# A change to a kernel

A Trainium2 kernel in raw Bass. Each change is traced through the code before it is run; then its result is given, and at the end why.

## The inputs

From the reference program:

~~~python
D_MODEL = 1024
BATCH = 1
SEQ = 1024
DEPTH = 1
CHUNK = 64
QUERY_BLOCK = 128
FOX_HEAD_DIM = 64
N_FOX_HEADS = (D_MODEL // 2) // FOX_HEAD_DIM
D_FOX = N_FOX_HEADS * FOX_HEAD_DIM
GDN_HEAD_DIM = 128
N_GDN_HEADS = (D_MODEL // 2) // GDN_HEAD_DIM
D_GDN = N_GDN_HEADS * GDN_HEAD_DIM
D_MIX = D_FOX + D_GDN
CONV_K = 4
D_FF = 4 * D_MODEL
EPS = 1e-6
PROJ_SIZES = (D_FOX, D_FOX, D_FOX, N_FOX_HEADS, D_GDN, D_GDN, D_GDN, N_GDN_HEADS, N_GDN_HEADS, D_GDN)
D_PROJ = sum(PROJ_SIZES)
kernel_name = "fox_gdn_hymba_sandwich_block"
_drawn_inputs = setup_inputs
def setup_inputs(seed: int = 0) -> dict:
    key = jax.random.key(seed)
    ks = jax.random.split(key, 16)
    f32 = jnp.float32
    def gain(k, n):
        return 1.0 + 0.1 * jax.random.normal(k, (n,), f32)
    x = jax.random.normal(ks[0], (BATCH, SEQ, D_MODEL), f32)
    pre_mix_norm = gain(ks[1], D_MODEL)
    w_in = jax.random.normal(ks[2], (D_MODEL, D_PROJ), f32) * D_MODEL ** -0.5
    fox_f_bias = 3.0 + 0.5 * jax.random.normal(ks[3], (N_FOX_HEADS,), f32)
    fox_out_norm = gain(ks[4], FOX_HEAD_DIM)
    gdn_conv_w = jax.random.normal(ks[5], (CONV_K, 3 * D_GDN), f32) * CONV_K ** -0.5
    gdn_a_log = jnp.log(jax.random.uniform(ks[6], (N_GDN_HEADS,), f32, 1.0, 16.0))
    dt = jnp.exp(jax.random.uniform(ks[7], (N_GDN_HEADS,), f32, np.log(1e-3), np.log(1e-1)))
    gdn_dt_bias = dt + jnp.log(-jnp.expm1(-dt))
    gdn_out_norm = gain(ks[8], GDN_HEAD_DIM)
    w_out = jax.random.normal(ks[9], (D_MIX, D_MODEL), f32) * D_MIX ** -0.5
    post_mix_norm = gain(ks[10], D_MODEL)
    pre_mlp_norm = gain(ks[11], D_MODEL)
    w_up = jax.random.normal(ks[12], (D_MODEL, D_FF), f32) * D_MODEL ** -0.5
    w_down = jax.random.normal(ks[13], (D_FF, D_MODEL), f32) * D_FF ** -0.5
    post_mlp_norm = gain(ks[14], D_MODEL)
    return {"x": x, "pre_mix_norm": pre_mix_norm, "w_in": w_in, "fox_f_bias": fox_f_bias,
            "fox_out_norm": fox_out_norm, "gdn_conv_w": gdn_conv_w, "gdn_a_log": gdn_a_log,
            "gdn_dt_bias": gdn_dt_bias, "gdn_out_norm": gdn_out_norm, "w_out": w_out,
            "post_mix_norm": post_mix_norm, "pre_mlp_norm": pre_mlp_norm, "w_up": w_up,
            "w_down": w_down, "post_mlp_norm": post_mlp_norm}
def setup_inputs(seed=0):
    import zlib
    import numpy as np
    out = dict(_drawn_inputs(seed))
    spreads = {}
    factors = {}
    for name, (base, spread) in spreads.items():
        noise = np.random.default_rng([zlib.crc32(name.encode()), seed]).standard_normal(out[name].shape)
        drawn = base * np.exp(spread * noise) if base else spread * noise
        out[name] = __import__('jax').numpy.asarray(drawn.astype(out[name].dtype))
    for name, factor in factors.items():
        out[name] = (out[name] * factor).astype(out[name].dtype)
    return out
~~~

## The kernel

This version passes the check below. Parts that the changes do not touch are left out, as marked.

~~~python
# ... lines 1 to 4 stand in the diff
F32R = mybir.dt.float32r
BF16 = mybir.dt.bfloat16
ALU = mybir.AluOpType
ACT = mybir.ActivationFunctionType
AX_X = mybir.AxisListType.X
P = 128
SEQ = 1024
D = 1024
# ... lines 13 to 19 left out
FOX_HEADS, FOX_DIM = 8, 64
GDN_HEADS, GDN_DIM = 4, 128
D_GDN = GDN_HEADS * GDN_DIM
D_FOX = FOX_HEADS * FOX_DIM
TAPS = 4
# ... lines 25 to 27 left out
FQ, FK, FV, FF = 0, D_FOX, 2 * D_FOX, 3 * D_FOX
GQ = FF + FOX_HEADS
GK, GV = GQ + D_GDN, GQ + 2 * D_GDN
GB = GQ + 3 * D_GDN
GA = GB + GDN_HEADS
GZ = GA + GDN_HEADS
# ... lines 34 to 39 left out
PAIR_KINDS = [("FV", 0), ("GZ", 0), ("GQ", 0), ("FQ", 0), ("GK", 0), ("FK", 0), ("GV", 0),
              ("FV", 2), ("GQ", 2), ("GZ", 2), ("GK", 2), ("FQ", 2), ("GV", 2), ("FK", 2)]
NPAIR = len(PAIR_KINDS)
CONV_KIND = {"GQ": 0, "GK": 1, "GV": 2}
def pair_is_conv(f):
    return PAIR_KINDS[f][0] in CONV_KIND
CONV_PAIRS = [f for f in range(NPAIR) if pair_is_conv(f)]
PAIR_OF = {(kind, h + side): f for f, (kind, h) in enumerate(PAIR_KINDS) for side in range(2)}
ROW_CUM, ROW_BETA, ROW_G, ROW_REST = 0, 32, 64, 96
BETA, MINUS_G, G_EXP, G_REST = range(4)
HT = NT // 2
IDENT, DECAY_MASK, LEVEL_MASK = 0, 1, 2
# ... lines 52 to 68 left out
ACT_READS = ("fv", "z", "knT", "qnT", "qdT", "kbT", "X", "W")
# ... lines 70 to 77 left out
PHASE, LAST_PHASE, FOX_START = 90.0, 34.0, 8.0
PLAN = {"pe": [], "act": [], "dve": [], "pool": [], "sp": []}
def at(engine, time, *item):
    PLAN[engine].append((time, item))
def plan_prep(p):
    steps = ([("fv", g, 0) for g in range(2)] if p == 0 else []) + HEAD_PREP
    names = [(p,) + s for s in steps] + [(p + 1, "fv", g, 0) for g in range(2) if p + 1 < GDN_HEADS]
    for n, name in enumerate(names):
        t = p * PHASE + (n + 0.5) * PHASE / len(names)
        h, what, g, lev = name
        at("pe", t, "fill", name)
        if what in ("k", "q"):
            at("act", t + 0.7, "square", name)
            at("dve", t + 1.4, "mean", name)
            at("pool", t + 1.9, "power", name)
            at("dve", t + 3.2, "scale", name)
# ... lines 94 to 104 stand in the diff
            at("pool", t + 1.5, "level", (h, g, 0))
# ... lines 106 to 110 left out
        if what in ("v", "z", "k", "q", "fv") and g == 1 and h + 1 < GDN_HEADS:
# ... lines 112 to 140 left out
def plan_fox():
    total, share = sum(fox_weight(i) for i in range(NFT)), 0.87
    starts, done = [], 0.0
    for i in range(NFT + 2):
        part = done / total
# ... lines 146 to 153 stand in the diff
        n, qb = divmod(i, NT)
        at("pool", b - 3.0, "queries", i)
        at("pe", b, "scores", i)
        at("dve", b + 0.6 + 0.07 * nk, "max", i)
        at("act", b + 1.6 + 0.2 * nk, "exp", i)
# ... lines 159 to 188 left out
ORDER = {engine: [item for _, item in sorted(items, key=lambda x: x[0])] for engine, items in PLAN.items()}
def numbered_of(engine, *kinds):
    return numbered([item for item in ORDER[engine] if item[0] in kinds])
FILLS = [item[1] for item in ORDER["pe"] if item[0] == "fill"]
FILL = numbered(FILLS)
# ... lines 194 to 203 left out
def norms_of(t):
    return max(count for (_, (_, tile)), count in NORM.items() if tile == t)
IN_PRE = 2
IN_BEFORE = [(0, 1), (1, 1), (0, 2), (1, 2)]
def in_turns(f):
    return (6, 7, 5, 4, 3) if f < IN_PRE else (1, 6, 7, 5, 2, 4, 3)
# ... lines 210 to 216 stand in the diff
        return ("A", "X", "B", "A")[IN_BEFORE.index((f, i))]
    return {1: "A", 2: "B"}.get(i, i)
IN_RING_BEFORE, _user = {}, {}
for _n in IN_SPLIT_ORDER:
    IN_RING_BEFORE[_n] = _user.get(in_ring_of(*_n))
    _user[in_ring_of(*_n)] = _n
def in_splits_after(f, i):
    if f + 1 == NPAIR:
        return ()
    count, target = IN_SPLIT[(0, 3)], 0
    for g in range(f + 1):
        for j in in_turns(g):
            count = max(count, target)
# ... lines 230 to 236 left out
CONV_SHARE = ((0, 2), (2, 4), (4, 6), (6, 8), (8, 10), (10, 11), (11, 12))
def conv_count(f, done):
    return len(CONV_OPS) * CONV_PAIRS.index(f) + done
def stores_of(f):
    return 32 * (f // 2 + 1)
# ... lines 242 to 245 left out
def build(nc, x, pre_mix_norm, w_in, fox_f_bias, fox_out_norm, gdn_conv_w, gdn_a_log,
# ... lines 247 to 253 left out
    with ExitStack() as ctx:
# ... lines 255 to 257 left out
        def banks(first, count=1):
            return ps[:, first * 512:(first + count) * 512]
        def placed(name, at, shape, dt=F32):
            return nc.alloc_sbuf_tensor_at(name, shape, dt, offset=at)
# ... lines 262 to 264 left out
        ident = const[:, IDENT, :]
        gates_all = placed("gates_all", 143616, [P, 4, GDN_HEADS, NT])
        conv_all = placed("conv_all", 144128, [P, TAPS * 3 * GDN_HEADS])
# ... lines 268 to 280 left out
        conv_rows = placed("conv_rows", 146880, [TAPS * 3 * GDN_HEADS, P])
# ... lines 282 to 288 left out
        gate_y = placed("gate_y", 131328, [P, SEQ])
        gate_u = placed("gate_u", 110848, [P, SEQ])
        gate_rows = gate_u
# ... lines 292 to 316 left out
        kk_raw = placed("kk_raw", 24704, [P, SEQ])
# ... lines 318 to 320 left out
        kd = [placed(f"kd{s}", at, [P, NT, P]) for s, at in enumerate(SET_AT)]
        qdT = [placed(f"qdT{s}", at + 4096, [P, NT, P]) for s, at in enumerate(SET_AT)]
        a_t = [placed(f"a_t{s}", at + 8192, [P, NT, P]) for s, at in enumerate(SET_AT)]
        w_all = [placed(f"w_all{s}", at + 12288, [P, NT, P]) for s, at in enumerate(SET_AT)]
# ... lines 325 to 330 stand in the diff
        probs_t = [placed(f"probs_t{s}", 135296 + 2048 * s, [P, 4, P]) for s in range(2)]
        q_hi = [placed(f"q_hi{s}", 139392 + 512 * s, [P, P], F32R) for s in range(2)]
        q_lo = [placed(f"q_lo{s}", 140416 + 512 * s, [P, P], F32R) for s in range(2)]
        state = placed("state", 141440, [P, P])
        v_new = placed("v_new", 141952, [P, P])
# ... lines 336 to 349 left out
# ... lines 350 to 356 stand in the diff
# ... lines 357 to 369 left out
        turned_ps = banks(4)
        fills = [banks(1), banks(2), banks(3)]
        scan_ps, fox_s, fox_t, fox_o = banks(0), banks(4, 2), banks(6), banks(7)
# ... lines 373 to 382 left out
        def conv_tap(f, s, tap):
# ... lines 384 to 389 stand in the diff
# ... lines 390 to 395 left out
        params_loaded = sem("params_loaded")
# ... lines 397 to 416 left out
        gate_act = sem("gate_act")
        gate_dve = sem("gate_dve")
        gate_turned = sem("gate_turned")
        conv_ready = sem("conv_ready")
        gates_copied = sem("gates_copied")
        gates_exp = sem("gates_exp")
        stored = sem("stored")
# ... lines 424 to 426 left out
        i_s_ready = sem("i_s_ready")
        i_hi_ready = sem("i_hi_ready")
        i_lo_ready = sem("i_lo_ready")
        i_done = sem("i_done")
        i_p1_copied = sem("i_p1_copied")
        i_c11_copied = sem("i_c11_copied")
        i_step = sem("i_step")
# ... lines 434 to 436 left out
        proj_stored = [sem(f"proj_stored{s}") for s in range(2)]
# ... lines 438 to 444 left out
        filled = sem("filled")
# ... lines 446 to 448 left out
        scan_v = sem("scan_v")
# ... lines 450 to 453 left out
        k_hi_ready = sem("k_hi_ready")
        k_lo_ready = sem("k_lo_ready")
# ... lines 456 to 463 left out
        fox_pv = sem("fox_pv")
# ... lines 465 to 468 left out
        tail_mean = sem("tail_mean")
# ... lines 470 to 474 left out
        def after(eng, f, i):
            eng.wait_ge(i_done, IN_UP[(f, i)])
# ... lines 477 to 479 left out
        PARAM_LOADS = 9
# ... lines 481 to 484 left out
        for _f in range(NPAIR):
# ... lines 486 to 499 left out
        def i_s_count(f, i):
            return 4 * f + I_S_ORDER.index(i) + 1
# ... lines 502 to 585 left out
        o_square = sem("o_square")
# ... lines 587 to 634 left out
        UP, SPLIT = numbered(UP_ORDER), numbered(SPLIT_ORDER)
# ... lines 636 to 722 left out
        def _(sp):
# ... lines 724 to 731 left out
            def load_i_top(f):
                sp.dma_start(i_top[f % 2][:, :, :], i_columns(f, 0)).then_inc(top_loaded[f % 2], 16)
            def load_i_bot(f):
                sp.dma_start(i_bot[f % 2][:, :, :], i_columns(f, 1)).then_inc(bot_loaded[f % 2], 16)
# ... lines 736 to 765 left out
            def store_pair(f):
                kind, h = PAIR_KINDS[f]
                for s in range(2):
                    if kind == "FV" or kind == "FK":
                        sp.wait_ge(i_step, in_c(f, "c12"))
                        sp.wait_ge(i_c11_copied, f + 1)
                        src = side(f, s)[:, HALO:HALO + SEQ]
                    else:
# ... lines 774 to 794 stand in the diff
                wait_projected(sp, "G" + kind.upper(), h)
                dst = c_raw[kind] if h else c_first[kind]
                sp.dma_start(dst[:, :], proj_dram[h, KIND_ROW["G" + kind.upper()], :, :]).then_inc(c_loaded[kind], 16)
            def load_v_fox(h):
                if h >= 1:
                    sp.wait_ge(filled, FILL[(h - 1, "fv", 1, 0)])
                wait_projected(sp, "FV", h)
                sp.dma_start((v_fox if h else v_fox_first)[:, :], proj_dram[h, KIND_ROW["FV"], :, :]).then_inc(v_fox_loaded, 16)
# ... lines 803 to 833 left out
            def load_w_out(c):
# ... lines 835 to 837 left out
# ... lines 838 to 862 stand in the diff
# ... lines 863 to 865 left out
                elif what == "fv":
# ... lines 867 to 986 left out
        def _(act):
# ... lines 988 to 1025 left out
            def p1_out(f):
                after(act, f, 1)
                if f >= 3:
                    act.wait_ge(i_step, in_c(f - 3, "u2"))
                elif f == 2:
                    act.wait_ge(gate_dve, 4)
                    act.wait_ge(gate_act, 5)
                nc.scalar.activation(i_p1[f % 3][:, :], i_bank(f, "a"), ACT.Copy).then_inc(i_p1_copied, 1)
# ... lines 1034 to 1041 left out
            def c11_out(f):
                after(act, f, 2)
                side_free(f)
                nc.scalar.activation(o_top[f % 2][:, tokens(0)], i_bank(f, "a"), ACT.Copy).then_inc(i_c11_copied, 1)
# ... lines 1046 to 1114 left out
            def gates(n):
# ... lines 1116 to 1118 left out
                elif n == 1:
                    act.wait_ge(gate_act, 1)
                    nc.scalar.activation(gate_u[:, :], gate_u[:, :], ACT.Exp, scale=-1.0).then_inc(gate_act, 1)
                elif n == 2:
                    nc.scalar.activation(row_a[:, 1:2], row_a[:, 0:1], ACT.Exp).then_inc(gate_act, 1)
                    act.wait_ge(gate_act, 2)
                    nc.scalar.activation(gate_u[:, :], gate_u[:, :], ACT.Ln, bias=1.0).then_inc(gate_act, 1)
            def gates_out(half):
                act.wait_ge(gate_turned, 2 + half)
# ... lines 1128 to 1168 stand in the diff
                    act.wait_ge(state_ready, (p - 1) * (NCHUNK + 1))
                last = decay[:, :, :].rearrange("p t d -> p (t d)")[:, CHUNK - 1::CHUNK]
                nc.scalar.activation(g_last[p % 2][:, :], last, ACT.Exp).then_inc(act_prep, 1)
            def decay_out(p):
                act.wait_ge(pool_prep, POOL_PREP[("decay", p)])
                for t in range(NT):
                    done = nc.scalar.activation(decay[:, t, :], decay[:, t, :], ACT.Exp, bias=gates_all[:, MINUS_G, p, t:t + 1])
                done.then_inc(act_prep, 1)
# ... lines 1177 to 1182 stand in the diff
                nc.scalar.activation((kn if what == "k" else qn)[:, :, :], bank4(FILL[name] - 1), ACT.Square).then_inc(act_prep, 1)
            def read(name):
                p, what, g, _ = name
                s, four = p % 2, slice(4 * g, 4 * g + 4)
# ... lines 1187 to 1192 stand in the diff
                    act.wait_ge(fox_pv, last_chunk(16 * (p - 1) - 1) + 1)
                nc.scalar.activation(dst, bank4(FILL[name] - 1), ACT.Copy).then_inc(act_prep, 1)
            def p_chunk(i, c):
                n = FOX_CHUNK[(i, c)]
                nb = min(4, FOX_TILES[i][2] + 1 - 4 * c)
                act.wait_ge(fox_turned, n + 1)
                if n >= 2:
                    act.wait_ge(fox_pv, n - 1)
                nc.scalar.activation(probs_t[0][:, 0:nb, :], fox_t[:, 0:nb * P].rearrange("p (t d) -> p t d", t=nb), ACT.Copy).then_inc(pt_act, 1)
            def fox_exps(i):
# ... lines 1203 to 1205 left out
                if n >= 2 and qb % HT == 0:
                    act.wait_ge(tail_mean, MEAN[("fox", n - 2, qb // HT)])
                nc.scalar.activation(probs[i % 2][:, 0:nk], probs[i % 2][:, 0:nk], ACT.Exp, bias=row_min[:, i % 2:i % 2 + 1], scale=-1.0,
                                     accum_out=row_sum[:, n % 2, qb:qb + 1]).then_inc(fox_exp, 1)
# ... lines 1210 to 1215 stand in the diff
                nc.scalar.activation(sq_fox[:, :], fox_o[:, 0:FOX_DIM], ACT.Square, accum_out=fox_ss[:, hh, qb:qb + 1]).then_inc(fox_read, 1)
            def o_out(h, c):
                n = h * NCHUNK + c
                act.wait_ge(state_ready, h * (NCHUNK + 1) + c + 2)
                nc.scalar.activation(mixed_gdn(c // HT, h)[:, c % HT, :], scan_ps[:, 2 * P:3 * P], ACT.Copy).then_inc(o_read, 1)
            def gdn_square(h, c):
# ... lines 1222 to 1229 left out
            def w_hi_part(c):
                act.wait_ge(group_loaded[NT + c], 16)
                if c == 0:
# ... lines 1233 to 1262 stand in the diff
                if t >= 2:
                    act.wait_ge(out_done, t - 1)
                nc.scalar.activation(m_hi[t % 2][:, :, :], mixed_banks(t).rearrange("p (k m) -> p k m", k=KT), ACT.Copy).then_inc(m_hi_ready, 1)
# ... lines 1266 to 1460 left out
        def _(dve):
# ... lines 1462 to 1474 left out
            def i_lo(f, i):
                r = in_ring_of(f, i)
                dve.wait_ge(i_hi_ready, IN_SPLIT[(f, i)])
                nc.vector.tensor_tensor(i_ring_lo[r][:, :, :], i_weights(f, i), i_ring_hi[r][:, :, :].bitcast(F32), ALU.subtract).then_inc(i_lo_ready, 1)
# ... lines 1479 to 1550 left out
            def gates_out(half):
                dve.wait_ge(gate_turned, 2 + half)
                cols = slice(half * HT, (half + 1) * HT)
                nc.vector.tensor_copy(gates_all[:, BETA, :, cols], turned_gates(ROW_BETA)).then_inc(gates_copied, 1)
                nc.vector.tensor_scalar(gates_all[:, MINUS_G, :, cols], turned_gates(ROW_G), -1.0, None, ALU.mult).then_inc(gates_copied, 1)
            def c_out(f, i):
# ... lines 1557 to 1579 left out
            def conv(f, a, b):
                for op in range(a, b):
# ... lines 1582 to 1585 left out
                    if tap > 1:
# ... lines 1587 to 1613 stand in the diff
                dve.wait_ge(act_prep, ACT_PREP[("square", name)])
                nc.vector.tensor_reduce(sums[:, which, :], tile[:, :, :], AX_X, ALU.add).then_inc(norm_sum, 1)
                dve.wait_ge(norm_sum, NORM_SUM[("mean", name)])
                nc.vector.tensor_scalar(means[:, which, :], sums[:, which, :], EPS, None, ALU.add).then_inc(dve_prep, 1)
            def norm_scale(name):
                p, what, g, _ = name
                which, tile = (0, kn) if what == "k" else (1, qn)
                dve.wait_ge(pool_prep, POOL_PREP[("power", name)])
                nc.vector.scalar_tensor_tensor(out=tile[:, :, :], in0=bank4(FILL[name] - 1), scalar=1.0 if what == "k" else GDN_DIM ** -0.5,
                                               in1=wide(powers[:, which, :], P), op0=ALU.mult, op1=ALU.mult).then_inc(dve_prep, 1)
            def k_beta(name):
                p, _, g, _ = name
# ... lines 1626 to 1631 stand in the diff
                s, four = p % 2, slice(4 * g, 4 * g + 4)
# ... lines 1633 to 1638 stand in the diff
                    dst = n_low[:, g, :, :] if what == "N" else a_t[s][:, four, :]
                    nc.vector.tensor_tensor(dst, src, decay[:, four, :], ALU.mult).then_inc(dve_prep, 1)
                elif what == "M0":
                    nc.vector.tensor_tensor(t_inv[:, g, :, :], stacked(ident, 4), src, ALU.subtract).then_inc(dve_prep, 1)
                elif what == "TX":
                    nc.vector.tensor_tensor(t_inv[:, g, :, :], t_inv[:, g, :, :], src, ALU.subtract).then_inc(dve_prep, 1)
# ... lines 1645 to 1650 left out
            def p_chunk(i, c):
                n = FOX_CHUNK[(i, c)]
                nb = min(4, FOX_TILES[i][2] + 1 - 4 * c)
                dve.wait_ge(fox_turned, n + 1)
                if n >= 2:
                    dve.wait_ge(fox_pv, n - 1)
                nc.vector.tensor_copy(probs_t[1][:, 0:nb, :], fox_t[:, 0:nb * P].rearrange("p (t d) -> p t d", t=nb)).then_inc(pt_dve, 1)
            def fox_scores(i):
# ... lines 1659 to 1667 left out
            def scan_v_new(h, c):
                dve.wait_ge(scan_v, h * NCHUNK + c + 1)
                nc.vector.tensor_tensor(v_new[:, :], u_all[h % 2][:, c, :], scan_ps[:, 0:P], ALU.subtract).then_inc(v_new_ready, 1)
            def scan_state(h, c):
                dve.wait_ge(scan_done, h * NCHUNK + c + 1)
                dve.wait_ge(state_ready, h * (NCHUNK + 1) + c + 1)
                nc.vector.scalar_tensor_tensor(out=state[:, :], in0=state[:, :], scalar=g_last[h % 2][:, c:c + 1],
                                               in1=scan_ps[:, P:2 * P], op0=ALU.mult, op1=ALU.add).then_inc(state_ready, 1)
            def state_zero(h):
                if h >= 1:
                    dve.wait_ge(state_ready, h * (NCHUNK + 1))
                nc.vector.memset(state[:, :], 0.0).then_inc(state_ready, 1)
            def mean(tail):
# ... lines 1681 to 1691 left out
            def fox_norm(n, qb):
# ... lines 1693 to 1698 left out
            def gdn_norm(h, c):
                dve.wait_ge(tail_power, TAIL[("gdn", h, c // HT)])
                dve.wait_ge(z_normed, h + 1)
# ... lines 1702 to 1735 stand in the diff
                nc.vector.tensor_tensor(m_lo[t % 2][:, :, :], mixed_banks(t).rearrange("p (k m) -> p k m", k=KT), m_hi[t % 2][:, :, :].bitcast(F32),
                                        ALU.subtract).then_inc(m_lo_ready, 1)
            def h2_lo_part(t):
                dve.wait_ge(h2_raw_ready, t + 1)
                cols = slice(t * P, (t + 1) * P)
                nc.vector.tensor_tensor(ba_lo[:, :, cols], banks(6, 2).rearrange("p (k m) -> p k m", k=KT), ba_hi[:, :, cols].bitcast(F32),
                                        ALU.subtract).then_inc(h2_lo_ready, 1)
# ... lines 1743 to 2149 left out
        def _(pe):
# ... lines 2151 to 2203 left out
            def turn_gates(half):
# ... lines 2205 to 2224 left out
            in_up(1, 2)
            pe.wait_ge(gate_w_lo_ready, 1)
            pe.wait_ge(x_lo, NT - 1)
            left = [(0, i_ba_hi[:, 0:HK, :], i_ba_lo[:, 0:HK, :]), (HK, i_ba_hi[:, HK:KT, :], i_ba_lo[:, HK:KT, :])]
# ... lines 2229 to 2244 stand in the diff
                last.then_inc(filled, 1)
            def four_turned(f, src):
                for i in range(4):
                    last = nc.tensor.transpose(bank(f)[:, i * P:(i + 1) * P], src(i), ident)
                last.then_inc(filled, 1)
            def prep(name):
# ... lines 2251 to 2258 left out
                f = FILL[name] - 1
# ... lines 2260 to 2267 stand in the diff
                        pe.wait_ge(v_fox_loaded, 16 * (p + 1))
# ... lines 2269 to 2319 left out
            def scores(i):
                n, qb = i // NT, i % NT
                pe.wait_ge(q_ready, i + 1)
                if qb == 0:
# ... lines 2324 to 2336 stand in the diff
                pe.wait_ge(pt_act if n % 2 == 0 else pt_dve, n // 2 + 1)
            def turn(i, c):
# ... lines 2339 to 2346 left out
            def times_v(i, c):
# ... lines 2348 to 2358 left out
            def scan_first(h, c):
# ... lines 2360 to 2363 left out
                if c == 0:
                    pe.wait_ge(act_prep, ACT_PREP[("read", (h, "W", 1, 0))])
                    pe.wait_ge(dve_prep, DVE_PREP[("read", (h, "U", 1, 0))])
                nc.tensor.matmul(scan_ps[:, 0:P], w_all[s][:, c, :], state[:, :], start=True, stop=True).then_inc(scan_v, 1)
            def scan_second(h, c):
                s = h % 2
                pe.wait_ge(v_new_ready, h * NCHUNK + c + 1)
# ... lines 2371 to 2390 stand in the diff
# ... lines 2391 to 2545 left out
    args.append(nc.dram_tensor("gate_dram", (FOX_HEADS + GDN_HEADS, SEQ), F32, kind="Internal").ap())
# ... lines 2547 to 2550 left out
~~~

## The check

Each version is built for the chip and then run in the instruction-level simulator with its race detector on. The run must end, and the outputs must be finite and agree with the reference within bounds. A version can fail by a data race, a semaphore race, a deadlock, NaN or inf, wrong values, a read of memory that it has not written, or a refusal by the build. The simulator fills memory that was never written with NaN and refuses most reads of bytes that still belong to an earlier tile.

## Change 1, to the kernel above

~~~diff
--- before.py
+++ after.py
@@ -1,4 +1,5 @@
 from contextlib import ExitStack
+import itertools
 import concourse.bass as bass
 from concourse import mybir
 F32 = mybir.dt.float32
@@ -94,11 +95,11 @@
             if what == "k":
                 at("dve", t + 3.9, "kb", name)
         else:
-            at("act" if what in ACT_READS else "dve", t + 0.7, "read", name)
+            at("act" if what in ACT_READS else "dve", t + (2.6 if (h, what, g) == (0, "v", 0) else 0.7), "read", name)
         if what == "k" and g == 0:
-            at("act", t + 0.1, "gl", h)
-            at("pool", t + 0.2, "decay", h)
-            at("act", t + 5.0, "decay", h)
+            at("act", t + (3.7 if h == 0 else 0.1), "gl", h)
+            at("pool", t + (4.9 if h == 0 else 0.2), "decay", h)
+            at("act", t + (5.8 if h == 0 else 5.0), "decay", h)
         if what in ("knT", "kbT", "qnT"):
             at("pool", t + 0.8, {"knT": "kd", "kbT": "kbg", "qnT": "qd"}[what], name)
         elif what == "N":
@@ -146,8 +147,8 @@
         starts.append(FOX_START + part / share * (GDN_HEADS * PHASE - FOX_START) if part < share
                       else GDN_HEADS * PHASE + (part - share) / (1 - share) * LAST_PHASE)
         done += fox_weight(i) if i < NFT else 2.5
-    at("act", FOX_START - 4.0, "k_hi", 0)
-    at("dve", FOX_START - 2.6, "k_lo", 0)
+    at("act", 0.0, "k_hi", 0)
+    at("dve", 0.0, "k_lo", 0)
     for i in range(NFT):
         b, nxt, end = starts[i], starts[i + 1], starts[i + 2]
         nk = FOX_TILES[i][2] + 1
@@ -210,7 +211,7 @@
 IN_SPLIT_ORDER, IN_UP_ORDER = list(IN_BEFORE), list(IN_BEFORE)
 for _f in range(NPAIR):
     IN_SPLIT_ORDER += [(_f, i) for i in in_turns(_f)]
-    IN_UP_ORDER += [(_f, i) for i in ((1, 6, 2, 7, 5, 4, 3) if _f == NPAIR - 1 else in_turns(_f))]
+    IN_UP_ORDER += [(_f, i) for i in ((1, 6, 5, 7, 2, 4, 3) if _f == NPAIR - 1 else in_turns(_f))]
 IN_UP, IN_SPLIT = numbered(IN_UP_ORDER), numbered(IN_SPLIT_ORDER)
 def in_ring_of(f, i):
     if (f, i) in IN_BEFORE:
@@ -325,6 +326,7 @@
         u_all = [placed(f"u_all{s}", at + 16384, [P, NT, P]) for s, at in enumerate(SET_AT)]
         z_tok = [placed(f"z_tok{s}", at + 20480, [P, NT, P]) for s, at in enumerate(SET_AT)]
         mixed_half = [placed(f"mixed_half{s}", at, [P, HT, D]) for s, at in enumerate((94336, 147392))]
+        k_first = placed("k_first", 159680, [P, SEQ], F32R)
         k_split = [placed(f"k_split{s}", 110720 + 4096 * s, [P, SEQ], F32R) for s in range(2)]
         cum_row = [placed(f"cum_row{s}", at, [P, SEQ]) for s, at in enumerate((123008, 118912))]
         probs = [placed(f"probs{s}", 127104 + 4096 * s, [P, SEQ]) for s in range(2)]
@@ -350,7 +352,7 @@
         wait_holder = placed("wait_holder", 146272, [P, 1])
         c_raw = {"z": placed("c_raw_z", 163776, [P, SEQ]), "v": placed("c_raw_v", 167872, [P, SEQ]),
                  "k": placed("c_raw_k", 180160, [P, SEQ]), "q": placed("c_raw_q", 184256, [P, SEQ])}
-        c_first = {"z": c_raw["z"], "v": c_raw["v"], "k": placed("c_first_k", 20608, [P, SEQ]), "q": placed("c_first_q", 73856, [P, SEQ])}
+        c_first = {"z": c_raw["z"], "v": placed("c_first_v", 147392, [P, SEQ]), "k": placed("c_first_k", 20608, [P, SEQ]), "q": c_raw["q"]}
         v_fox_first = placed("v_fox_first", 28800, [P, SEQ])
         v_fox = placed("v_fox", 171968, [P, SEQ])
         decay = placed("decay", 176064, [P, NT, P])
@@ -384,6 +386,8 @@
             kind, h = PAIR_KINDS[f]
             col = (tap * 3 + CONV_KIND[kind]) * GDN_HEADS + h + s
             return conv_all[:, col:col + 1]
+        def k_parts(n):
+            return k_split[n % 2] if n else k_first
         def mixed_fox(half, h):
             return mixed_half[half][:, :, h * P:(h + 1) * P]
         def mixed_gdn(half, h):
@@ -774,21 +778,6 @@
                         sp.wait_ge(post_done, POST[(f, s)])
                         src = conv_y[s][:, :] if pair_is_conv(f) else side(f, s)[:, HALO:HALO + SEQ]
                     sp.dma_start(proj_dram[h + s, KIND_ROW[kind], :, :], src).then_inc(proj_stored[f % 2], 16)
-            for f in range(NPAIR):
-                if f + 2 < NPAIR:
-                    sp.wait_ge(i_s_ready, i_s_count(f, 3))
-                    sp.wait_ge(i_lo_ready, IN_SPLIT[(f, 4)])
-                    load_i_top(f + 2)
-                    load_i_bot(f + 2)
-                if f >= 2 and pair_is_conv(f - 2):
-                    store_pair(f - 2)
-                if f >= 1 and not pair_is_conv(f - 1):
-                    store_pair(f - 1)
-                if f == 2:
-                    sp.wait_ge(gate_dve, 5)
-                    sp.dma_start(gate_dram[0:FOX_HEADS, :], gate_rows[ROW_CUM:ROW_CUM + FOX_HEADS, :]).then_inc(stored, 16)
-                    sp.dma_start(gate_dram[FOX_HEADS:FOX_HEADS + GDN_HEADS, :], gate_rows[ROW_G:ROW_G + GDN_HEADS, :]).then_inc(stored, 16)
-            sp.wait_ge(stored, 32)
             def load_c(kind, h):
                 if h >= 1:
                     sp.wait_ge(filled, FILL[(h - 1, kind, 1, 0)])
@@ -838,25 +827,43 @@
                 if c >= 7:
                     sp.wait_ge(w_out_lo, c - 6)
                 sp.dma_start(w_out_raw[c % 7][:, :, :], w_out_k[:, :, c * P:(c + 1) * P]).then_inc(group_loaded[NT + c], 16)
+            for f in range(NPAIR):
+                if f + 2 < NPAIR:
+                    sp.wait_ge(i_s_ready, i_s_count(f, 3))
+                    sp.wait_ge(i_lo_ready, IN_SPLIT[(f, 4)])
+                    load_i_top(f + 2)
+                    load_i_bot(f + 2)
+                if f == NPAIR - 1:
+                    sp.wait_ge(i_s_ready, i_s_count(f - 1, 3))
+                    sp.wait_ge(i_lo_ready, IN_SPLIT[(f - 1, 4)])
+                    load_c("k", 0)
+                    load_v_fox(0)
+                if f >= 2 and pair_is_conv(f - 2):
+                    store_pair(f - 2)
+                if f >= 1 and not pair_is_conv(f - 1):
+                    store_pair(f - 1)
+                if f == 2:
+                    sp.wait_ge(gate_dve, 5)
+                    sp.dma_start(gate_dram[0:FOX_HEADS, :], gate_rows[ROW_CUM:ROW_CUM + FOX_HEADS, :]).then_inc(stored, 16)
+                    sp.dma_start(gate_dram[FOX_HEADS:FOX_HEADS + GDN_HEADS, :], gate_rows[ROW_G:ROW_G + GDN_HEADS, :]).then_inc(stored, 16)
+            sp.wait_ge(stored, 32)
             sp.wait_ge(i_lo_ready, len(IN_SPLIT_ORDER))
             sp.wait_ge(i_s_ready, 4 * NPAIR)
-            load_c("k", 0)
             load_kk(0)
-            load_v_fox(0)
             after(sp, NPAIR - 1, 1)
             load_q2(0)
             after(sp, NPAIR - 1, 6)
+            load_c("v", 0)
             load_cum(0)
-            after(sp, NPAIR - 1, 2)
+            after(sp, NPAIR - 1, 5)
             load_c("q", 0)
             after(sp, NPAIR - 1, 7)
             load_g_row(0)
             store_pair(NPAIR - 2)
-            load_c("v", 0)
+            load_c("z", 0)
             store_pair(NPAIR - 1)
-            load_c("z", 0)
+            after(sp, NPAIR - 1, 2)
             load_fox(1)
-            after(sp, NPAIR - 1, 5)
             for item in ORDER["sp"]:
                 what, n = item[1:]
                 if what == "fox":
@@ -1128,41 +1135,13 @@
                 act.wait_ge(gates_copied, 2 * half + 2)
                 for kind, row in ((G_EXP, ROW_G), (G_REST, ROW_REST)):
                     nc.scalar.activation(gates_all[:, kind, :, half * HT:(half + 1) * HT], turned_gates(row), ACT.Exp).then_inc(gates_exp, 1)
-            for f in range(NPAIR):
-                for n, i in enumerate(in_turns(f)):
-                    if i == 1:
-                        p1_out(f)
-                    elif i == 2:
-                        c11_out(f)
-                    for g, j in in_splits_after(f, i):
-                        i_hi(g, j)
-                    if f == 0:
-                        gates(n)
-                    if f == 1 and n == 2:
-                        act.wait_ge(gate_dve, 4)
-                        nc.scalar.activation(gate_rows[ROW_BETA:ROW_BETA + GDN_HEADS, :], gate_y[ROW_BETA:ROW_BETA + GDN_HEADS, :], ACT.Exp,
-                                             scale=-1.0).then_inc(gate_act, 1)
-                    if f == 2 and n in (1, 4):
-                        gates_out(n // 4)
-                    if f >= 1 and pair_is_conv(f - 1):
-                        if n < 2:
-                            tap0(f - 1, n)
-                        elif n == 4:
-                            post(f - 1, 0)
-                    elif f >= 1 and PAIR_KINDS[f - 1][0] in ("GZ", "FQ") and n < 2:
-                        post(f - 1, n)
-                    if f >= 2 and n == 0 and pair_is_conv(f - 2):
-                        post(f - 2, 1)
-                    if f == NPAIR - 1 and n == 6:
-                        post(f - 1, 1)
             def k_hi(n):
                 act.wait_ge(kk_loaded, 32 * (n + 1))
-                if n >= 2:
+                if n >= 3:
                     act.wait_ge(fox_scored, NT * (n - 1))
                 elif n == 0:
-                    for s in range(2):
-                        act.wait_ge(proj_stored[s], stores_of(NPAIR - 2 + s))
-                nc.scalar.activation(k_split[n % 2][:, :], kk_raw[:, :], ACT.Copy).then_inc(k_hi_ready, 1)
+                    after(act, NPAIR - 1, 6)
+                nc.scalar.activation(k_parts(n)[:, :], kk_raw[:, :], ACT.Copy).then_inc(k_hi_ready, 1)
             def g_last_out(p):
                 act.wait_ge(g_row_loaded, 16 * (p + 1))
                 if p >= 2:
@@ -1177,6 +1156,8 @@
             def square(name):
                 p, what, g, _ = name
                 act.wait_ge(filled, FILL[name])
+                if p == 0 and g == 0:
+                    after(act, NPAIR - 1, 5)
                 if g == 1 or p >= 1:
                     before = (p, {"k": "knT", "q": "qnT"}[what], 0, 0) if g == 1 else (p - 1, {"k": "knT", "q": "qnT"}[what], 1, 0)
                     act.wait_ge(pool_prep, POOL_PREP[("kd" if what == "k" else "qd", before)])
@@ -1187,6 +1168,8 @@
                 dst = {"fv": v_tok[s][:, four, :], "z": z_tok[s][:, four, :], "knT": knT[:, :, :], "qnT": qnT[:, :, :], "kbT": kbT[:, :, :],
                        "qdT": qdT[s][:, four, :], "X": xb[:, g, :, :], "W": w_all[s][:, four, :]}[what]
                 act.wait_ge(filled, FILL[name])
+                if what == "fv" and g == 0 and p == 0:
+                    act.wait_ge(i_lo_ready, len(IN_SPLIT_ORDER))
                 if what == "z" and g == 0 and p >= 2:
                     act.wait_ge(mixed_ready, NORM[("gdn", (p - 2, NT - 1))])
                 if what == "fv" and g == 0 and p >= 2:
@@ -1210,6 +1193,11 @@
             def fox_out(i):
                 h, hh, qb = FOX_TILES[i]
                 act.wait_ge(fox_pv, last_chunk(i) + 1)
+                if i == 0:
+                    for s in range(2):
+                        act.wait_ge(proj_stored[s], stores_of(NPAIR - 2 + s))
+                if i == HT:
+                    act.wait_ge(filled, FILL[(0, "v", 1, 0)])
                 nc.scalar.activation(mixed_fox(qb // HT, h)[:, qb % HT, hh * FOX_DIM:(hh + 1) * FOX_DIM], fox_o[:, 0:FOX_DIM], ACT.Copy)
                 if i >= 1:
                     act.wait_ge(fox_read, i)
@@ -1233,30 +1221,62 @@
                     act.wait_ge(filled, len(FILLS))
                     act.wait_ge(dve_prep, DVE_PREP[("read", (GDN_HEADS - 1, "U", 1, 0))])
                 nc.scalar.activation(big_hi[:, :, c * P:(c + 1) * P], w_out_raw[c % 7][:, :, :], ACT.Copy).then_inc(w_out_hi, 1)
-            for item in ORDER["act"]:
-                kind, n = item[:2]
-                if kind == "square":
-                    square(n)
-                elif kind == "read":
-                    read(n)
-                elif kind == "gl":
-                    g_last_out(n)
-                elif kind == "decay":
-                    decay_out(n)
-                elif kind == "exp":
-                    fox_exps(n)
-                elif kind == "copy":
-                    p_chunk(n, item[2])
-                elif kind == "out":
-                    fox_out(n)
-                elif kind == "o":
-                    o_out(n, item[2])
-                elif kind == "o_square":
-                    gdn_square(n, item[2])
-                elif kind == "k_hi":
-                    k_hi(n)
-                else:
-                    w_hi_part(n)
+            heads = iter(ORDER["act"])
+            def take(count):
+                for item in itertools.islice(heads, count):
+                    kind, n = item[:2]
+                    if kind == "square":
+                        square(n)
+                    elif kind == "read":
+                        read(n)
+                    elif kind == "gl":
+                        g_last_out(n)
+                    elif kind == "decay":
+                        decay_out(n)
+                    elif kind == "exp":
+                        fox_exps(n)
+                    elif kind == "copy":
+                        p_chunk(n, item[2])
+                    elif kind == "out":
+                        fox_out(n)
+                    elif kind == "o":
+                        o_out(n, item[2])
+                    elif kind == "o_square":
+                        gdn_square(n, item[2])
+                    elif kind == "k_hi":
+                        k_hi(n)
+                    else:
+                        w_hi_part(n)
+            for f in range(NPAIR):
+                for n, i in enumerate(in_turns(f)):
+                    if i == 1:
+                        p1_out(f)
+                    elif i == 2:
+                        c11_out(f)
+                    for g, j in in_splits_after(f, i):
+                        i_hi(g, j)
+                    if f == 0:
+                        gates(n)
+                    if f == 1 and n == 2:
+                        act.wait_ge(gate_dve, 4)
+                        nc.scalar.activation(gate_rows[ROW_BETA:ROW_BETA + GDN_HEADS, :], gate_y[ROW_BETA:ROW_BETA + GDN_HEADS, :], ACT.Exp,
+                                             scale=-1.0).then_inc(gate_act, 1)
+                    if f == 2 and n in (1, 4):
+                        gates_out(n // 4)
+                    if f == NPAIR - 1:
+                        take({1: 1, 3: 3, 6: 1}.get(n, 0))
+                    if f >= 1 and pair_is_conv(f - 1):
+                        if n < 2:
+                            tap0(f - 1, n)
+                        elif n == 4:
+                            post(f - 1, 0)
+                    elif f >= 1 and PAIR_KINDS[f - 1][0] in ("GZ", "FQ") and n < 2:
+                        post(f - 1, n)
+                    if f >= 2 and n == 0 and pair_is_conv(f - 2):
+                        post(f - 2, 1)
+                    if f == NPAIR - 1 and n == 6:
+                        post(f - 1, 1)
+            take(None)
             heads_over(act)
             def m_hi_part(t):
                 act.wait_ge(m_turned, t + 1)
@@ -1587,27 +1607,10 @@
                         dve.wait_ge(conv_step, conv_count(f, op))
                     nc.vector.scalar_tensor_tensor(out=dst, in0=side(f, s)[:, n * HALF + tap:(n + 1) * HALF + tap], scalar=conv_tap(f, s, tap),
                                                    in1=dst, op0=ALU.mult, op1=ALU.add).then_inc(conv_step, 1)
-            for f in range(NPAIR):
-                for n, i in enumerate(in_turns(f)):
-                    if i > 2:
-                        c_out(f, i)
-                    for g, j in in_splits_after(f, i):
-                        i_lo(g, j)
-                    if f == 0 and n >= 3:
-                        gates(n - 3)
-                    if f == 1 and n < 3:
-                        gates(n + 2)
-                    if f == 1 and n == 0:
-                        dve.wait_ge(gate_turned, 1)
-                        nc.vector.tensor_copy(conv_all[:, :], turned_ps[:, 0:TAPS * 3 * GDN_HEADS]).then_inc(conv_ready, 1)
-                    if f == 2 and n in (1, 4):
-                        gates_out(n // 4)
-                    if f >= 1 and pair_is_conv(f - 1):
-                        conv(f - 1, *CONV_SHARE[n])
             def k_lo(n):
                 dve.wait_ge(k_hi_ready, n + 1)
                 lower = slice(FOX_DIM, 2 * FOX_DIM)
-                nc.vector.tensor_tensor(k_split[n % 2][lower, :], kk_raw[lower, :], k_split[n % 2][lower, :].bitcast(F32), ALU.subtract).then_inc(k_lo_ready, 1)
+                nc.vector.tensor_tensor(k_parts(n)[lower, :], kk_raw[lower, :], k_parts(n)[lower, :].bitcast(F32), ALU.subtract).then_inc(k_lo_ready, 1)
             def norm_mean(name):
                 p, what, g, _ = name
                 which, tile = (0, kn) if what == "k" else (1, qn)
@@ -1626,6 +1629,8 @@
                 dve.wait_ge(dve_prep, DVE_PREP[("scale", name)])
                 if p >= 1:
                     dve.wait_ge(filled, FILL[(p - 1, "W", g, 0)])
+                elif g == 0:
+                    after(dve, NPAIR - 1, 4)
                 nc.vector.tensor_tensor(kbg[:, g, :, :], kn[:, :, :], wide(gates_all[:, BETA, p, 4 * g:4 * g + 4], P), ALU.mult).then_inc(dve_prep, 1)
             def read(name):
                 p, what, g, lev = name
@@ -1633,6 +1638,8 @@
                 src = bank4(FILL[name] - 1)
                 dve.wait_ge(filled, FILL[name])
                 if what == "v":
+                    if p == 0 and g == 0:
+                        after(dve, NPAIR - 1, 4)
                     nc.vector.tensor_tensor(vb[:, g, :, :], src, wide(gates_all[:, BETA, p, four], P), ALU.mult).then_inc(dve_prep, 1)
                 elif what in ("N", "A"):
                     dve.wait_ge(act_prep, ACT_PREP[("decay", p)])
@@ -1702,34 +1709,58 @@
                 o = mixed_gdn(c // HT, h)[:, c % HT, :]
                 nc.vector.scalar_tensor_tensor(out=o, in0=o, scalar=gdn_ms[:, c:c + 1], in1=z_tok[h % 2][:, c, :],
                                                op0=ALU.mult, op1=ALU.mult).then_inc(mixed_ready, 1)
-            for item in ORDER["dve"]:
-                kind, n = item[:2]
-                if kind == "mean":
-                    norm_mean(n)
-                elif kind == "scale":
-                    norm_scale(n)
-                elif kind == "kb":
-                    k_beta(n)
-                elif kind == "read":
-                    read(n)
-                elif kind == "max":
-                    fox_scores(n)
-                elif kind == "copy":
-                    p_chunk(n, item[2])
-                elif kind == "k_lo":
-                    k_lo(n)
-                elif kind == "zero":
-                    state_zero(n)
-                elif kind == "v_new":
-                    scan_v_new(n, item[2])
-                elif kind == "state":
-                    scan_state(n, item[2])
-                elif kind == "tail_mean":
-                    mean(n)
-                elif n == "fox":
-                    fox_norm(*item[2])
-                else:
-                    gdn_norm(*item[2])
+            heads = iter(ORDER["dve"])
+            def take(count):
+                for item in itertools.islice(heads, count):
+                    kind, n = item[:2]
+                    if kind == "mean":
+                        norm_mean(n)
+                    elif kind == "scale":
+                        norm_scale(n)
+                    elif kind == "kb":
+                        k_beta(n)
+                    elif kind == "read":
+                        read(n)
+                    elif kind == "max":
+                        fox_scores(n)
+                    elif kind == "copy":
+                        p_chunk(n, item[2])
+                    elif kind == "k_lo":
+                        k_lo(n)
+                    elif kind == "zero":
+                        state_zero(n)
+                    elif kind == "v_new":
+                        scan_v_new(n, item[2])
+                    elif kind == "state":
+                        scan_state(n, item[2])
+                    elif kind == "tail_mean":
+                        mean(n)
+                    elif n == "fox":
+                        fox_norm(*item[2])
+                    else:
+                        gdn_norm(*item[2])
+            for f in range(NPAIR):
+                for n, i in enumerate(in_turns(f)):
+                    if i > 2:
+                        c_out(f, i)
+                    for g, j in in_splits_after(f, i):
+                        i_lo(g, j)
+                    if f == 0 and n >= 3:
+                        gates(n - 3)
+                    if f == 1 and n < 3:
+                        gates(n + 2)
+                    if f == 1 and n == 0:
+                        dve.wait_ge(gate_turned, 1)
+                        nc.vector.tensor_copy(conv_all[:, :], turned_ps[:, 0:TAPS * 3 * GDN_HEADS]).then_inc(conv_ready, 1)
+                    if f == 2 and n in (1, 4):
+                        gates_out(n // 4)
+                    if f == NPAIR - 1:
+                        take({2: 1, 4: 1, 5: 2}.get(n, 0))
+                    if f >= 1 and pair_is_conv(f - 1):
+                        conv(f - 1, *CONV_SHARE[n])
+                    if f == NPAIR - 1 and n == 4:
+                        take(1)
+            take(None)
             heads_over(dve)
             def m_lo_part(t):
                 dve.wait_ge(m_hi_ready, t + 1)
@@ -2229,16 +2260,6 @@
             gate_products(0, left)
             pe.wait_ge(x_bt_lo, I_BT[(3, 1)])
             gate_products(1, [left[0], (0, i_bt_hi[5][:, :, :], i_bt_lo[5][:, :, :]), (HK, i_bt_hi[3][:, :, :], i_bt_lo[3][:, :, :])])
-            for f, i in IN_UP_ORDER[len(IN_BEFORE):]:
-                if (f, i) == (1, 6):
-                    pe.wait_ge(params_loaded, 16 * PARAM_LOADS)
-                    pe.wait_ge(i_c11_copied, 2)
-                    nc.tensor.transpose(turned_ps[:, 0:TAPS * 3 * GDN_HEADS], conv_rows[:, :], ident[0:TAPS * 3 * GDN_HEADS, 0:TAPS * 3 * GDN_HEADS]).then_inc(gate_turned, 1)
-                if (f, i) == (2, 1):
-                    turn_gates(0)
-                if (f, i) == (2, 2):
-                    turn_gates(1)
-                in_up(f, i)
             def four_products(f, lhs, rhs):
                 for i in range(4):
                     last = nc.tensor.matmul(bank(f)[:, i * P:(i + 1) * P], lhs(i), rhs(i), start=True, stop=True)
@@ -2260,8 +2281,8 @@
                 if f >= NFILL_BANKS:
                     wait_read(pe, FILLS[f - NFILL_BANKS])
                 else:
-                    pe.wait_ge(i_c11_copied, NPAIR)
-                    pe.wait_ge(i_step, 5 * NPAIR)
+                    pe.wait_ge(i_c11_copied, NPAIR - 1)
+                    pe.wait_ge(i_step, 5 * (NPAIR - 1))
                 tok = [slice((4 * g + i) * P, (4 * g + i + 1) * P) for i in range(4)]
                 if what == "fv":
                     if g == 0:
@@ -2324,13 +2345,15 @@
                     pe.wait_ge(k_lo_ready, n + 1)
                 if i == 0:
                     pe.wait_ge(masks_ready, 2)
+                    pe.wait_ge(i_c11_copied, NPAIR)
+                    pe.wait_ge(i_step, 5 * NPAIR)
                 else:
                     pe.wait_ge(fox_max, i)
                 nk = (qb + 1) * P
                 for ks in range(0, nk, 512):
                     ke = min(ks + 512, nk)
-                    nc.tensor.matmul(fox_s[:, ks:ke], q_hi[i % 2][:, :], k_split[n % 2][:, ks:ke], start=True, stop=False)
-                    nc.tensor.matmul(fox_s[:, ks:ke], q_lo[i % 2][:, :], k_split[n % 2][:, ks:ke], start=False, stop=True)
+                    nc.tensor.matmul(fox_s[:, ks:ke], q_hi[i % 2][:, :], k_parts(n)[:, ks:ke], start=True, stop=False)
+                    nc.tensor.matmul(fox_s[:, ks:ke], q_lo[i % 2][:, :], k_parts(n)[:, ks:ke], start=False, stop=True)
                 nc.tensor.matmul(fox_s[:, qb * P:nk], ident_bf[:, :], causal_bf[:, :], start=False, stop=True,
                                  skip_group_check=True).then_inc(fox_scored, 1)
             def wait_copied(n):
@@ -2371,20 +2394,35 @@
                 nc.tensor.matmul(scan_ps[:, 2 * P:3 * P], qdT[s][:, c, :], state[:, :], start=True, stop=False)
                 nc.tensor.matmul(scan_ps[:, 2 * P:3 * P], a_t[s][:, c, :], v_new[:, :], start=False, stop=True)
                 nc.tensor.matmul(scan_ps[:, P:2 * P], kd[s][:, c, :], v_new[:, :], start=True, stop=True).then_inc(scan_done, 1)
-            for item in ORDER["pe"]:
-                kind, n = item[:2]
-                if kind == "fill":
-                    prep(n)
-                elif kind == "scores":
-                    scores(n)
-                elif kind == "turn":
-                    turn(n, item[2])
-                elif kind == "pv":
-                    times_v(n, item[2])
-                elif kind == "scan_v":
-                    scan_first(n, item[2])
-                else:
-                    scan_second(n, item[2])
+            heads = iter(ORDER["pe"])
+            def take(count):
+                for item in itertools.islice(heads, count):
+                    kind, n = item[:2]
+                    if kind == "fill":
+                        prep(n)
+                    elif kind == "scores":
+                        scores(n)
+                    elif kind == "turn":
+                        turn(n, item[2])
+                    elif kind == "pv":
+                        times_v(n, item[2])
+                    elif kind == "scan_v":
+                        scan_first(n, item[2])
+                    else:
+                        scan_second(n, item[2])
+            for f, i in IN_UP_ORDER[len(IN_BEFORE):]:
+                if (f, i) == (1, 6):
+                    pe.wait_ge(params_loaded, 16 * PARAM_LOADS)
+                    pe.wait_ge(i_c11_copied, 2)
+                    nc.tensor.transpose(turned_ps[:, 0:TAPS * 3 * GDN_HEADS], conv_rows[:, :], ident[0:TAPS * 3 * GDN_HEADS, 0:TAPS * 3 * GDN_HEADS]).then_inc(gate_turned, 1)
+                if (f, i) == (2, 1):
+                    turn_gates(0)
+                if (f, i) == (2, 2):
+                    turn_gates(1)
+                in_up(f, i)
+                if f == NPAIR - 1:
+                    take({7: 3, 2: 1, 4: 1}.get(i, 0))
+            take(None)
             pe.wait_ge(w_out_lo, KT)
             def turn_mixed(t):
                 pe.wait_ge(mixed_ready, norms_of(t))
~~~

### Trace

1. The hunks, in order.
   - Plan: `itertools` is imported. The first v read, `gl` and both `decay` items of head 0 move later, and `k_hi`/`k_lo` of head 0 move to time 0.
   - Up order of pair 13: `(1,6,2,7,5,4,3)` becomes `(1,6,5,7,2,4,3)`.
   - Buffers: `k_first` is new at 159680. `c_first` v moves to 147392, and q moves to `c_raw["q"]` at 184256. `k_parts` selects the K buffer.
   - SP: the pair loop moves below the helpers. `load_c("k",0)` and `load_v_fox(0)` go inside trip 13, and the later loads are reordered.
   - ACT, DVE and PE: the pair loops move below the head helpers and call `take` in the last pair. New waits appear in `square`, both `read`s, `k_beta`, `fox_out` and `scores`. The first-fill waits drop to `NPAIR - 1`, and `k_hi(0)` loses its wait on `proj_stored`.

2. Python scope. `take` has its own `kind, n`, so it does not disturb the enumerated `n`. `islice(heads, None)` drains the rest, and a count of 0 takes nothing. Each queue has one iterator, so the total item order is unchanged. The printed helpers stand above their loop. This closes.

3. Space of `k_first`. It spans 159680 to 163776 and `c_raw["z"]` starts there, so there is no spill. `mixed_half[1]` spans 147392 to 163776, so `k_first` is its row tile 3 and `c_first["v"]` (147392 to 151488) is its row tile 0.
   - Can fox output overwrite v? Tile 0 of half 1 is first written at i = 4, and `if i == HT: act.wait_ge(filled, FILL[(0, "v", 1, 0)])` stands before it.
   - Can it overwrite K? Tile 3 is first written at i = 7, after `fox_pv` of tile 7. That follows `scores(7)`, the last reader for n = 0.
   - The gdn writes come through the scan of head 0, which waits for read U, downstream of v. For tile 3, ACT also has `fox_out(7)` long before in planned order.
   Both closed.

4. K buffer rotation. n = 0 uses `k_first`, n = 1 `k_split[1]`, n = 2 `k_split[0]` and n = 3 `k_split[1]`. The guard `if n >= 3` waits for `fox_scored` 16 at n = 3, so tiles 8 to 15 (n = 1) are scored. n = 4 waits for 24, which covers n = 2. n = 2 has no earlier K user. Both matmuls in `scores` and both operands in `k_lo` use `k_parts`, and the tile is F32R as before. Closed.

5. Early loads of k and v_fox. Trip 13 waits for `i_s_count(12, 3)` and `IN_SPLIT[(12, 4)]`, exactly what a load of a pair 14 into parity 0 would wait for. Their addresses 20608 and 28800 straddle `kk_raw` (24704), which keeps the full waits, so they fit parity-0 staging buffers; the placement lines are left out. Pairs 4 and 0 were stored in earlier trips, and trip 13 itself stores nothing (pair 11 is FQ, pair 12 is GV), so the `proj_stored` background is the same as before.

6. PSUM. Fills use banks 1, 2 and 3. `turned_ps` in bank 4 waits for the copy of pair 1's product in bank "a", which suggests odd pairs on banks 4 to 7 and even pairs on 0 to 3. Pair 13 then leaves 1 to 3 alone, and `i_c11_copied` 13 with `i_step` 65 says that pair 12 is read out. `scores(0)`, in banks 4 and 5, now waits for 14 and 70. The Trainium skill (PSUM) makes unsynchronised access to one bank and quadrant by two engines an error; these waits are the guard. `i_bank` itself is left out.

7. The changed up order. Could product 5 before 7 break a count? `c_out` waits through `IN_UP`, which is renumbered. DVE still visits 6, 7, 5, 4, 3; 7 is then met at the fourth product. A wait on 7 used to imply product 2 and now implies 5 instead. `load_fox(1)`, formerly after 5 (set 1,6,2,7,5), is now after 2 (set 1,6,5,7,2), the same set. `load_c("z",0)` moves before `store_pair(13)`, but `store_pair(12)` needs `post(12,1)`. That needs the last conv share, which DVE issues after `c_out(13,3)`, so all products are done. `load_g_row` after 7 no longer covers 2, and its destination's former owner is not printed.

8. Deadlock around the taken items. PE takes three fills after product 7, one after 2 and one after 4. If the fifth item were `scores(0)`, it would wait for `i_step` 70 before product (13,3) is issued, and hang. `scores(0)` is planned at 8.0, so the fifth fill at 4.5·90/N must be earlier, which needs N above 50. `HEAD_PREP` is left out. Its kinds times two groups, with several X/TX levels, plausibly give about 54, so the fills fall near 0.8, 2.5, 4.2, 5.8 and 7.5.
   - ACT then takes `k_hi`; then fv, fv, square k; then square q or `gl`, which lie close together in the plan.
   - DVE takes `k_lo`, mean, scale, kb (8.1) and v (8.4), before `max` at about 8.7. The wait on product 4 in kb and v matches n = 5, where `c_out(13,4)` was just done.
   Besides the loads of their sources, the fourth and fifth fills wait only for ACT's two fv reads, already taken at n = 3. `gl` needs `load_g_row`, which SP issues before `store_pair(12)`, so `post(12,1)` is not circular. No cycle is found on this count.

9. Early writes over projection memory. `square` waits for product 5. The fv read waits for all splits. `k_hi(0)` waits for 6, and kb and vb wait for 4. Later fills come after product 3 on PE, and the skill says that matmuls complete in program order, so knT and its successors are covered.

10. The removed `proj_stored` wait. Formerly `k_hi(0)` held back the later ACT items and the fox scores until pairs 12 and 13 were stored. What now writes a store source early? `mixed_half[0]` starts with `fox_out(0)`, which carries the wait. `k_hi(1)` follows it on ACT in planned order. `probs` at 127104 comes after `scores(0)`, hence after `i_step` 70; `gate_y` at 131328 together with `p1_out` at f = 2 suggests the `i_p1` buffers there, not store sources.
    One place stays open: `load_fox(1)` may write `cum_row[1]` (118912 to 123008), formerly ordered behind stores if it waits on `k_lo_ready`. Whether a conv or side buffer reaches those bytes, or whether a q reload delays it until ACT has passed `fox_out(0)`, stands in lines left out. No fault is shown there.

11. Weighing. The printed waits close each visible new reuse. The riskiest new access is `fox_out` into half 1 over `c_first["v"]`, closed by the `filled` wait at `i == HT`. A race on store sources through `load_fox(1)` is the chief remaining possibility, and a miscounted `take` giving a deadlock comes second. The forecast is a pass.

Verdict before the run: it passes the check (chance of passing: 66 in 100).

### Result

The version passed the check. It also gave the right result on a Trainium2 chip.

## Why change 1 passed

A near version failed with a data race:

~~~text
RaceCondition: Single-core race (core 0)
WRITE(mixed_half0_154) without proper synchronization with prior op READ(o_top1_125) that updates proj_stored1 to 208, but this WRITE only waited on proj_stored1 >= 192. The prior op is SDMA packets on HWDGE queue of SP (qSPDynamicHW) engines 0,1,2,3,4,5,6,7,8,9,10,11,12,13,14,15 (#90 on engine 0).
Prior Instruction I-496 :  SP DMACopy wait:S[i_c11_copied]>=14 out=[dt.float32@proj_dram_set+2621440:[[1024, 128], [1, 1024]]] in=[dt.float32@o_top1_125_set+3:[[1027, 128], [1, 1024]]] queue=qSPDynamicHW mode=Copy oob_is_err=True cce_op=AluOpType.bypass single_packet=False ant_dge_precooked=True  update:S[proj_stored1]+=16
[cut]
~~~

From that version to this one:

~~~diff
--- before.py
+++ after.py
@@ -1140,7 +1140,4 @@
                 if n >= 3:
                     act.wait_ge(fox_scored, NT * (n - 1))
-                elif n == 1:
-                    for s in range(2):
-                        act.wait_ge(proj_stored[s], stores_of(NPAIR - 2 + s))
                 elif n == 0:
                     after(act, NPAIR - 1, 6)
@@ -1197,4 +1194,7 @@
                 h, hh, qb = FOX_TILES[i]
                 act.wait_ge(fox_pv, last_chunk(i) + 1)
+                if i == 0:
+                    for s in range(2):
+                        act.wait_ge(proj_stored[s], stores_of(NPAIR - 2 + s))
                 if i == HT:
                     act.wait_ge(filled, FILL[(0, "v", 1, 0)])
~~~

The change removes from `k_hi(0)` the wait on both `proj_stored` semaphores, which had held `k_hi(0)` and every ACT item after it behind the last pair stores. The place that could most easily break is `mixed_half[0]`: placed at 94336 with shape `[P, HT, D]`, it spans 16384 bytes per partition, to 110720, and the message shows that it overlaps `o_top1`, which `store_pair(NPAIR - 1)` reads by DMA.

In this version `fox_out(0)`, the first fox write into that half, is preceded on ACT by `for s in range(2): act.wait_ge(proj_stored[s], stores_of(NPAIR - 2 + s))`. With pair 12, `stores_of` gives 32 * 7 = 224, and with pair 13 also 224.

The near version put that loop in `k_hi(1)`. The plan lines that place `out` and `k_hi(1)` are left out, but the message shows that a write of `mixed_half0` came before that wait, with only `proj_stored1 >= 192` known. The named store raises the count to 208: it is the first of pair 13's two, since 192 = 32 * 6 is the total through pair 11. Its `i_c11_copied >= 14` wait agrees with pair 13, an FK pair.

The rule comes from the code and the message, and the skill's DMA page agrees: only the full completion count shows that a DMA is done. Waiting for 224 covers both stores.

The trace in hindsight. The forecast was right. Step 10 decided it: it named `mixed_half[0]` as the store-source risk and pointed to the `fox_out(0)` wait, which is exactly what the near version lacked in time. Step 3 correctly closed the half-1 reuse at i = 4 and i = 7.

Steps 5 and 6 rested on left-out placements and `i_bank`; step 8 estimated the length of `HEAD_PREP`; step 10's `load_fox(1)` doubt also rested on unseen lines. The pass settles for the simulator that no race or deadlock arises there, and the chip run gave the right result.

Step 7 is false on one point: in the old code `load_fox(1)` stood before `after(sp, NPAIR - 1, 5)`, not after it, so the two sets it compares are not what ordered the old load. This does no harm: by the step's own argument `store_pair(NPAIR - 2)`, which precedes `load_fox(1)` in both versions, already follows all products.

To carry over. When a wait is removed from the head of a queue, list every later write it ordered, and check that the replacement stands before the first write into the memory a DMA store still reads, with the full completion count.
